# A change to a kernel

A Trainium2 kernel in raw Bass. Each change is traced through the code before it is run; then its result is given, and at the end why.

## The inputs

From the reference program:

~~~python
D_MODEL = 1024
BATCH = 1
SEQ = 128
DEPTH = 1
DEC_BATCH = 1
DEC_SEQ = 512
PAST_LEN = 128
GRID_W = 64
HG_HEADS = 4
HG_DK = 128
HG_DV = 128
HG_CHUNK = 64
DA_HEADS = 4
DA_DQK = 64
DA_DV = 2 * DA_DQK
Q_BLOCK = 128
N_EXPERTS = 16
EC_CAPACITY = 2
D_FF_EXPERT = 1024
ROPE_BASE = 10000.0
EPS = 1e-6
HG_W = HG_HEADS * HG_DK
HG_WV = HG_HEADS * HG_DV
DA_WQK = DA_HEADS * 2 * DA_DQK
DA_WV = DA_HEADS * DA_DV
SPLIT_SIZES = (HG_W, HG_W, HG_W, HG_WV, HG_WV, DA_WQK, DA_WQK, DA_WV, 2 * D_MODEL)
N_IN = sum(SPLIT_SIZES)
kernel_name = 'hybrid_hgrn2_diffattn_ec_moe_diffusion_step'
_drawn_inputs = setup_inputs
def setup_inputs(seed: int = 0) -> dict:
    key = jax.random.key(seed)
    ks = jax.random.split(key, 26)
    def nrm(k, shape, s):
        return jax.random.normal(k, shape, jnp.float32) * s
    D = D_MODEL
    return {
        'x_prompt': nrm(ks[0], (BATCH, SEQ, D), 1.0),
        'x_sample': nrm(ks[1], (DEC_BATCH, DEC_SEQ, D), 1.0),
        'cache_k': nrm(ks[2], (DEC_BATCH, DEPTH, PAST_LEN, DA_HEADS, 2, DA_DQK), 1.0),
        'cache_v': nrm(ks[3], (DEC_BATCH, DEPTH, PAST_LEN, DA_HEADS, DA_DV), 1.0),
        'state_hgrn': nrm(ks[4], (DEC_BATCH, DEPTH, 2, HG_HEADS, HG_DK, HG_DV), 0.5),
        'c': nrm(ks[5], (DEC_BATCH, D), 1.0),
        'c_ctx': nrm(ks[6], (D,), 1.0),
        'norm1_w': 1.0 + nrm(ks[7], (DEPTH, D), 0.02),
        'norm2_w': 1.0 + nrm(ks[8], (DEPTH, D), 0.02),
        'w_mod': nrm(ks[9], (DEPTH, D, 6 * D), 0.5 * D ** -0.5),
        'b_mod': nrm(ks[10], (DEPTH, 6 * D), 0.02),
        'w_in': nrm(ks[11], (DEPTH, D, N_IN), D ** -0.5),
        'b_gate': nrm(ks[12], (DEPTH, 2 * D), 0.02),
        'hgrn_lb_logits': nrm(ks[13], (2, DEPTH + 1, HG_W), 0.1),
        'hgrn_norm_w': 1.0 + nrm(ks[14], (DEPTH, HG_HEADS, HG_DV), 0.02),
        'qk_norm_w': 1.0 + nrm(ks[15], (DEPTH, 2, DA_DQK), 0.02),
        'diff_lambda': nrm(ks[16], (DEPTH, 4, DA_DQK), 0.1),
        'diff_subln_w': 1.0 + nrm(ks[17], (DEPTH, DA_DV), 0.02),
        'w_branch_hgrn': nrm(ks[18], (DEPTH, HG_WV, D), HG_WV ** -0.5),
        'w_branch_attn': nrm(ks[19], (DEPTH, DA_WV, D), DA_WV ** -0.5),
        'w_out': nrm(ks[20], (DEPTH, D, D), D ** -0.5),
        'router_w': nrm(ks[21], (DEPTH, D, N_EXPERTS), D ** -0.5),
        'w_exp_gate': nrm(ks[22], (DEPTH, N_EXPERTS, D, D_FF_EXPERT), D ** -0.5),
        'w_exp_up': nrm(ks[23], (DEPTH, N_EXPERTS, D, D_FF_EXPERT), D ** -0.5),
        'w_exp_down': nrm(ks[24], (DEPTH, N_EXPERTS, D_FF_EXPERT, D), D_FF_EXPERT ** -0.5),
    }
def setup_inputs(seed=0):
    import zlib
    import numpy as np
    out = dict(_drawn_inputs(seed))
    spreads = {}
    factors = {'cache_k': 3.467,
     'cache_v': 2.863,
     'state_hgrn': 8.0,
     'norm1_w': 3.01,
     'norm2_w': 8.0,
     'b_gate': 8.0,
     'hgrn_norm_w': 8.0,
     'qk_norm_w': 2.776,
     'diff_lambda': 7.664,
     'diff_subln_w': 25.076}
    for name, (base, spread) in spreads.items():
        noise = np.random.default_rng([zlib.crc32(name.encode()), seed]).standard_normal(out[name].shape)
        drawn = base * np.exp(spread * noise) if base else spread * noise
        out[name] = jnp.asarray(drawn.astype(out[name].dtype))
    for name, factor in factors.items():
        out[name] = (out[name] * factor).astype(out[name].dtype)
    return out
~~~

## The kernel

This version passes the check below. Parts that the changes do not touch are left out, as marked.

~~~python
from contextlib import ExitStack
import concourse.bass as bass
from concourse import mybir
F32 = mybir.dt.float32
F32R = mybir.dt.float32r
U32 = mybir.dt.uint32
U8 = mybir.dt.uint8
I32 = mybir.dt.int32
ALU = mybir.AluOpType
ACT = mybir.ActivationFunctionType
AX_X = mybir.AxisListType.X
P = 128
D = 1024
KD = D // P
NCTX, NLAT, NPAST = 128, 512, 128
T = NCTX + NLAT
NT = T // P
H = 4
DQK = 64
NE = 16
CAP_LAT, CAP_CTX = 2 * NLAT // NE, 2 * NCTX // NE
CAP = CAP_LAT + CAP_CTX
EPS = 1e-6
SCALE = DQK ** -0.5
LAM_INIT = 0.2
LEVELS = 7
C_HQ, C_FF, C_FB, C_HI, C_HG, C_DQ, C_DK, C_DV, C_GL = (512 * i for i in range(9))
TOK = [C_DQ, C_DK, C_DV, C_HI, C_HG]
K_ID, K_MASK, K_RESET, K_SEL, K_COS, K_SIN = 0, 128, 128 + 14 * 64, 1664, 2048, 2304
K_N = K_SIN + 256
M8 = 14 * 64 // 4
K_COLS = 245
def fused_step(nc, A, outs):
    y_prompt, y_sample, new_k, new_v, new_state = outs
    xn_rows = nc.dram_tensor("xn_rows", (T, D), F32, kind="Internal").ap()
    y_rows = nc.dram_tensor("y_rows", (T, D), F32, kind="Internal").ap()
    gl_raw = nc.dram_tensor("gl_raw", (16, P, T), F32, kind="Internal").ap()
    w_in, w_mod = A["w_in"][0], A["w_mod"][0]
    x_tile = [A["x_prompt"][0]] + [A["x_sample"][0, i * P:(i + 1) * P, :] for i in range(4)]
    with ExitStack() as ctx:
        def sem(name):
            return ctx.enter_context(nc.semaphore(name))
        N_ARENA = 30680
        arena = ctx.enter_context(nc.sbuf_tensor("arena", [P, N_ARENA], F32))[:, :]
        top = [0]
        def take(n):
            a = arena[:, top[0]:top[0] + n]
            top[0] += n
            assert top[0] <= N_ARENA, (top[0], N_ARENA)
            return a
        NRAW = 3
        raw = [take(2048) for _ in range(NRAW)]
        o_x = top[0]
        X = take(12544)
# ... lines 55 to 70 left out
        def late(k, n):
            return rest[:, k - K_RESET:k - K_RESET + n]
# ... lines 73 to 77 left out
        def col(n):
            at[0] += n
            return cols[:, at[0] - n:at[0]]
# ... lines 81 to 112 left out
        def part(base, n):
            return X[:, base:base + n]
# ... lines 115 to 130 left out
        QB = part(11264, 1280).rearrange("p (d t) -> p d t", d=2)
# ... lines 132 to 136 left out
        E = [part(4480, 1280).rearrange("p (d t) -> p d t", d=2), part(5760, 1280).rearrange("p (d t) -> p d t", d=2)]
        KS = [part(b, 1280).rearrange("p (d t) -> p d t", d=2) for b in (7040, 11264)]
        QC = [part(b, 640).rearrange("p (d t) -> p d t", d=2) for b in (8320, 10624)]
        attn = part(8960, 640)
        SC = part(9600, 768).rearrange("p (d j e) -> p d j e", d=2, j=3)
        SO = part(10368, 256).rearrange("p (d e) -> p d e", d=2)
# ... lines 143 to 174 left out
        NRE = 6
# ... lines 176 to 179 left out
        NHL = 3
        Wh = [ctx.enter_context(nc.sbuf_tensor(f"w_hi{s}", [P, 2048], F32R))[:, :] for s in range(NHL)]
        Wl = [ctx.enter_context(nc.sbuf_tensor(f"w_lo{s}", [P, 2048], F32R))[:, :] for s in range(NHL)]
        act_hi = ctx.enter_context(nc.sbuf_tensor("act_hi", [P, KD, T], F32R))[:, :, :]
        act_lo = ctx.enter_context(nc.sbuf_tensor("act_lo", [P, KD, T], F32R))[:, :, :]
        brow = arena[:, o_vso + 2048:o_vso + 2560]
        yq = [v_hg, arena[:, o_vso + 2560:o_vso + 5120].rearrange("p (i n) -> p i n", i=NT)]
        kctx = yq[1][:, 0, :]
        xh, xl = (w[:, 0, :].rearrange("p (k t) -> p k t", k=KD) for w in (act_hi, act_lo))
        ah, al = (w[:, 1, :].rearrange("p (k t) -> p k t", k=KD) for w in (act_hi, act_lo))
        PS = ctx.enter_context(nc.psum_tensor("ps", [P, 4096], F32))[:, :]
        def pair(n):
            return PS[:, 1024 * n:1024 * n + 1024]
        def bank(b):
            return PS[:, 512 * b:512 * b + 512]
        xpsum = pair(3).rearrange("p (k t) -> p k t", k=KD)[:, :, 0:CAP]
        def as2(a):
            return a.rearrange("p (b t) -> p b t", b=2)[:, :, 0:320]
        def halves(a):
            return a.rearrange("p (b t) -> p b t", b=2)
        full = [sem(f"psum_full{n}") for n in range(4)]
        free = [sem(f"psum_free{n}") for n in range(4)]
        ledger = [0] * 4
        USE = {}
        def use(key, pr, units=2, beside=0):
            assert key not in USE
            USE[key] = (pr, ledger[pr] - beside, ledger[pr] + units, units)
            ledger[pr] += units
        PIECES, RAWNO, SPLITNO, RELEASE = [], {}, {}, {}
        def piece(key, srcs, split=True):
            RAWNO[key] = len(PIECES)
            if split:
                SPLITNO[key] = len(SPLITNO)
            PIECES.append((key, srcs, split))
        def rows(w, c0, n, k0, k):
            return w[k0 * P:(k0 + k) * P, c0:c0 + n].rearrange("(k p) n -> p k n", p=P)
        def mod_pieces(j):
            for s in range(2):
                piece(("mod", j, s), [(0, 512, 4, rows(w_mod, 512 * j, 512, 4 * s, 4))], split=False)
        ITER = [(h, i) for h in range(H) for i in range(NT)]
        NI = len(ITER)
        STEPS = []
        for j in range(4):
            mod_pieces(j)
            STEPS.append(("mod", j))
        for i in range(NT):
            STEPS.append(("xT", i))
        STEPS.append(("split",))
        def gl_piece(c):
            piece(("gl", c), [(0, 256, 8, rows(w_in, C_GL + 256 * c, 256, 0, 8))])
        def head_pieces(h):
            piece(("f", h), [(0, 128, 8, rows(w_in, C_FF + 128 * h, 128, 0, 8)), (1024, 128, 8, rows(w_in, C_FB + 128 * h, 128, 0, 8))])
            piece(("q", h), [(0, 128, 8, rows(w_in, C_HQ + 128 * h, 128, 0, 8))])
        def br_piece(b, n):
            w = A[("w_branch_hgrn", "w_branch_attn")[b]][0]
            piece(("br", b, n), [(0, 512, 4, rows(w, 512 * n, 512, 0, 4))])
        def out_piece(n, s):
            piece(("out", n, s), [(0, 512, 4, rows(A["w_out"][0], 512 * n, 512, 4 * s, 4))])
        def split(*key):
            STEPS.append(("sp", key))
        for g in range(5):
            for s in range(2):
                piece(("tok", g, s), [(0, 512, 4, rows(w_in, TOK[g], 512, 4 * s, 4))])
        for c in range(5):
            gl_piece(c)
        head_pieces(0)
        head_pieces(1)
        gl_piece(5)
        head_pieces(2)
        mod_pieces(6)
        gl_piece(6)
        head_pieces(3)
        mod_pieces(7)
        gl_piece(7)
        br_piece(0, 0)
        br_piece(1, 0)
        mod_pieces(8)
        br_piece(0, 1)
        mod_pieces(9)
        mod_pieces(4)
        br_piece(1, 1)
        mod_pieces(5)
        for n in range(2):
            for s in range(2):
                out_piece(n, s)
        order = [k for k, _, sp in PIECES if sp]
        for key in order[0:2]:
            split(*key)
        for n in range(10):
            g, s = n // 2, n % 2
            split(*order[n + 2])
            STEPS.append(("tok", g, s))
            if s == 0 and g in (1, 2):
                STEPS.append(("qkT", g - 1))
        def half(k, pr):
            STEPS.append(("gl", k // 2, k % 2, pr))
        def drain(k):
            STEPS.append(("glv", k // 2, k % 2))
        at_da = {2: ("gl", 2), 6: ("gl", 3), 10: ("gl", 4), 14: ("f", 0), 18: ("q", 0)}
        STEPS.append(("da", -1))
        for n in range(NI + 2):
            STEPS.append(("da", n))
            if 1 <= n - 1 <= 20:
                drain(n - 2)
            if n in at_da:
                split(*at_da[n])
            if 1 <= n <= 20:
                half(n - 1, 3)
        def projections(h):
            return [("pf", h, 0, 0), ("pf", h, 0, 1), ("pf", h, 1, 0), ("pf", h, 1, 1), ("pq", h, 0), ("pq", h, 1)]
        split("f", 1)
        STEPS += projections(0)[0:2] + [("f", 0, 0)] + projections(0)[2:4] + [("f", 0, 1)]
        split("q", 1)
        STEPS += projections(0)[4:6]
        STEPS += [("fa", 0, 0), ("fa", 0, 1), ("q", 0)]
        split("gl", 5)
        STEPS += [("pre", 0), ("diag", 0)]
        LEVEL_SPLITS = {(0, 4): ("f", 2), (0, 6): ("q", 2), (1, 0): ("gl", 6), (1, 4): ("f", 3), (1, 6): ("q", 3), (2, 0): ("gl", 7),
                        (2, 4): ("br", 0, 0), (2, 6): ("br", 1, 0), (3, 0): ("br", 0, 1)}
        for h in range(H):
            todo = projections(h + 1) if h + 1 < H else []
            k0 = 20 + 4 * h
            for lv in range(LEVELS):
                if (h, lv) in LEVEL_SPLITS:
                    split(*LEVEL_SPLITS[h, lv])
                STEPS.append(("lev", h, lv))
                if todo:
                    STEPS.append(todo.pop(0))
                if h + 1 < H and lv in (3, 5):
                    STEPS.append(("f", h + 1, lv // 2 - 1))
                if h + 1 < H and lv in (4, 6):
                    STEPS.append(("fa", h + 1, lv // 2 - 2))
                if lv == 0:
                    if h:
                        STEPS.append(("sq", h - 1))
                        drain(k0 - 1)
                        STEPS.append(("oT", h - 1))
                    STEPS.append(("dattn", h))
            if h + 1 < H:
                half(k0, 1)
            STEPS.append(("prep", h))
            if h + 1 < H:
                drain(k0)
                STEPS.append(("q", h + 1))
            STEPS.append(("mod", 6 + h))
            if h + 1 < H:
                half(k0 + 1, 1)
                drain(k0 + 1)
            STEPS.append(("states", h))
            if h + 1 < H:
                half(k0 + 2, 1)
                drain(k0 + 2)
            STEPS.append(("o", h))
            if h + 1 < H:
                STEPS += [("pre", h + 1), ("diag", h + 1)]
                half(k0 + 3, 0)
            else:
                STEPS += [("mod", 4), ("sq", h), ("oT", h)]
        LATE = [4, 5, 10, 11]
        for c in range(8):
            STEPS.append(("mrg", c))
            if c == 3:
                split("br", 1, 1)
                split("out", 0, 0)
                STEPS.append(("mod", 5))
        for n in range(2):
            for s in range(2):
                if (n, s) == (0, 0):
                    split("out", 0, 1)
                    split("out", 1, 0)
                if (n, s) == (0, 1):
                    split("out", 1, 1)
                STEPS.append(("out", n, s))
        for i in range(NT + 1):
            STEPS.append(("h2T", i))
        for j in LATE[2:]:
            mod_pieces(j)
            STEPS.append(("mod", j))
        STEPS.append(("top",))
        def modpair(j):
            return 3 if 6 <= j < 10 else 2
        for st in STEPS:
# ... lines 362 to 373 left out
            elif k == "xT":
                use(("xT", st[1]), 3)
            elif k in ("tok", "out") and st[2] == 0:
                for i in range(NT):
                    use((k, st[1], i), i // 2, 1, i % 2)
# ... lines 379 to 381 left out
            elif k == "da":
# ... lines 383 to 386 left out
                if 0 <= n < NI:
                    use(("AT", n), 2)
            elif k == "pf" and st[3] == 0:
                use(("f", st[1], st[2]), st[2])
            elif k == "pq" and st[2] == 0:
                use(("q", st[1]), 0)
            elif k == "diag":
# ... lines 394 to 399 left out
            elif k == "states":
# ... lines 401 to 404 left out
                use(("U", h, 1), 2, 1, 1)
            elif k == "gl":
                pr = st[3]
                if pr == 3:
                    use(("gl", st[1], st[2]), pr)
                else:
                    use(("gl", st[1], st[2]), pr, 1, 1)
            elif k == "mrg":
                c = st[1]
# ... lines 414 to 423 left out
        def filled(eng, key):
            eng.wait_ge(full[USE[key][0]], USE[key][2])
        def release(ins, key):
            return ins.then_inc(free[USE[key][0]], USE[key][3])
        def begin(pe, key):
            if USE[key][1]:
                pe.wait_ge(free[USE[key][0]], USE[key][1])
        def wrote(ins, key):
            return ins.then_inc(full[USE[key][0]], USE[key][3])
# ... lines 433 to 469 left out
        count = [0] * NRAW
        for n, (key, srcs, split) in enumerate(PIECES):
            count[n % NRAW] += 16 * len(srcs)
            rawfill[key] = count[n % NRAW]
        modno = {}
        for key, srcs, split in PIECES:
            if not split:
                modno[key] = len(modno) + 1
        used, nw, nr = {}, 0, 0
        for key, _, _ in PIECES:
            k = key[0]
            if k == "mod":
# ... lines 482 to 494 left out
            elif k == "q":
                used[key] = (full[0], USE[key][2])
            elif k == "gl":
                pr, _, made, _ = USE["gl", 2 * key[1] + 1, 1]
                used[key] = (full[pr], made)
            elif k == "br":
                c = 4 * key[2] + 3
                used[key] = (full[USE[("my", c)][0]], USE[("my", c)][2])
        def landed(eng, key):
            eng.wait_ge(s_raw[RAWNO[key] % NRAW], rawfill[key])
        def rawv(key):
            return raw[RAWNO[key] % NRAW]
        def hl(key):
            s = SPLITNO[key] % NHL
            return Wh[s], Wl[s]
        SPLITS = [k for k, _, sp in PIECES if sp]
        assert [st[1] for st in STEPS if st[0] == "sp"] == SPLITS
        def gl_bank(c, b):
            pr = USE["gl", c, b][0]
            return bank(7) if pr == 3 else bank(2 * pr + b)
        oaT = pair(2)[:, 640:640 + P]
        def oa_made(eng, n):
            if n + 2 < NI:
                filled(eng, ("AT", n + 2))
            else:
                eng.wait_ge(s_oaT, n + 3 - NI)
        def width(key):
            return 1024 if key[0] == "q" else 2048
        block = ctx.enter_context(nc.Block())
        @block.sync
        def _(sp):
            small = [
                (ident, A["const"][:, K_ID:K_ID + 128]),
                (rest, A["const"][:, K_RESET:K_N]),
                (cols, A["cols"]),
                (mask32, A["const"][:, K_MASK:K_RESET]),
                (lamv, A["diff_lambda"][0].partition_broadcast(P)),
                (ckT.rearrange("p h t -> p (h t)"), A["ckT"]),
                (cv, A["cache_v"][0, 0].rearrange("t h d -> t (h d)")),
            ]
            for dst, src in small[0:3]:
                sp.dma_start(dst, src).then_inc(s_small, 16)
            def load(n):
                key, srcs, split = PIECES[n]
                if n >= NRAW:
                    old = PIECES[n - NRAW][0]
                    if old in SPLITNO:
                        sp.wait_ge(s_lo, SPLITNO[old] + 1)
                    else:
                        sp.wait_ge(*used[old])
                for off, cols, k, src in srcs:
                    dst = raw[n % NRAW][:, off:off + cols * k].rearrange("p (k n) -> p k n", k=k)
                    sp.dma_start(dst, src).then_inc(s_raw[n % NRAW], 16)
            def load_x(i):
                if i >= 2:
                    filled(sp, ("xT", i - 2))
                sp.dma_start(xt[i % 2], x_tile[i]).then_inc(s_x[i % 2], 16)
            def load_brow(j):
                sp.dma_start((brow11 if j == 11 else brow)[0:1, :], A["b_mod"][0:1, 512 * j:512 * j + 512]).then_inc(s_brow11 if j == 11 else s_brow, 16)
            load(0)
            load(1)
            load_x(0)
            load(2)
            load_x(1)
            for dst, src in small[3:]:
                sp.dma_start(dst, src).then_inc(s_late, 16)
            for n in range(3, 8):
                load(n)
            for i in range(2, NT):
                load_x(i)
            out_at = {"nk": RAWNO[("tok", 3, 1)], "nv": RAWNO[("tok", 4, 1)]}
            for n in range(8, len(PIECES) - 1):
                if n == out_at["nk"]:
                    sp.wait_ge(s_qr, 2 * NT)
                    sp.dma_start(new_k[0, 0].rearrange("t h m d -> t (h m d)"), kctx).then_inc(s_nk, 16)
                    for d in range(2):
                        sp.dma_start(state0[:, d], A["state_hgrn"][0, 0, d].rearrange("h k e -> k h e")).then_inc(s_st0, 16)
                if n == out_at["nv"]:
                    sp.wait_ge(free[USE[("tok", 2, 0)][0]], USE[("tok", 2, 0)][2])
                    sp.dma_start(new_v[0, 0].rearrange("t h d -> t (h d)"), vd[:, 0, :]).then_inc(s_nv, 16)
                if n == RAWNO[("br", 1, 1)]:
                    filled(sp, ("o", H - 1))
                    load_brow(4)
                    for b in range(2):
                        sp.wait_ge(s_gst[b], 16 * 16)
                    for c in range(8):
                        sp.dma_start(gate[:, c::8, :], gl_raw[c::8].rearrange("j p t -> p j t")).then_inc(s_gin[c], 16)
                if n == RAWNO[("out", 0, 0)]:
                    filled(sp, ("g1", 4, 1))
                    load_brow(5)
                load(n)
                old = next((k for k, lag in ((PIECES[n - 3][0], 3), (PIECES[n - 6][0], 6)) if k[0] == "gl" and (k[1] < 5) == (lag == 3)), None)
                if old:
                    for k in range(4 * old[1], 4 * old[1] + 4):
                        sp.wait_ge(free[USE["gl", k // 2, k % 2][0]], USE["gl", k // 2, k % 2][2])
                        sp.dma_start(gl_raw[k // 2, :, 320 * (k % 2):320 * (k % 2) + 320], gst[k % 2]).then_inc(s_gst[k % 2], 16)
                if n == RAWNO[("out", 0, 0)]:
                    sp.wait_ge(s_mg, 8)
                    for i in range(NT):
                        sp.dma_start(x1[:, i, :], x_tile[i]).then_inc(s_x1in, 16)
                    sp.dma_start(router, A["router_w"][0].rearrange("(k p) e -> p k e", p=P)).then_inc(s_x1in, 16)
            filled(sp, ("g1", 5, 1))
            load_brow(10)
            load_brow(11)
            for i in range(NT):
                sp.wait_ge(s_x1, NT + i + 1)
                sp.dma_start(y_rows[i * P:(i + 1) * P, :], x1[:, i, :]).then_inc(s_yrow, 16)
            for i in range(NT):
                sp.wait_ge(s_xn2, i + 1)
                sp.dma_start(xn_rows[i * P:(i + 1) * P, :], xn2[i % 2]).then_inc(s_xrow[i % 2], 16)
            load(len(PIECES) - 1)
            wg, wu, wd = (A[n][0] for n in ("w_exp_gate", "w_exp_up", "w_exp_down"))
            def epiece(w, e, k, slot):
                src = w[bass.ds(e, 1), bass.ts(k, 2 * P), :].rearrange("a (k p) n -> p (a k) n", p=P)
                sp.dma_start(eraw[slot].rearrange("p (k n) -> p k n", k=2), src).then_inc(s_er[slot], 16)
            sp.wait_ge(s_yrow, 16 * NT)
            sp.wait_ge(s_xn2, NT)
            sp.wait_ge(s_sq2, NT)
            for n in range(8):
                if n == NRE - NRAW:
                    sp.wait_ge(s_lo, len(SPLITS))
                    sp.wait_ge(*used[("mod", LATE[-1], 1)])
                if n >= NRE:
                    sp.wait_ge(s_el, n - NRE + 1)
                epiece(wg if n < 4 else wu, 0, n % 4, n % NRE)
            with sp.Fori(1, NE) as e:
                for j in range(12):
                    sp.wait_ge(s_el, e * 12 + (j - 4 - NRE + 1))
                    if j < 4:
                        epiece(wg, e, j, (j + 2) % NRE)
                    elif j < 8:
                        epiece(wu, e, j - 4, (j + 2) % NRE)
                    else:
                        epiece(wd, e - 1, j - 8, (j + 2) % NRE)
            for j in range(4):
                sp.wait_ge(s_el, 188 + j - NRE + 1)
                epiece(wd, NE - 1, j, (188 + j) % NRE)
            sp.wait_ge(s_scat, 16 * NE)
            sp.dma_start(y_prompt[0], y_rows[0:NCTX, :]).then_inc(s_yout, 16)
            sp.dma_start(y_sample[0], y_rows[NCTX:T, :]).then_inc(s_yout, 16)
            sp.wait_ge(s_nk, 16)
            sp.wait_ge(s_nv, 16)
            sp.wait_ge(s_st, 16 * H)
            sp.wait_ge(s_yout, 32)
        @block.gpsimd
        def _(pool):
            g = nc.gpsimd
            chain = [0]
            def link(ins):
                chain[0] += 1
                ins.then_inc(s_pool, 1)
                pool.wait_ge(s_pool, chain[0])
            g.memset(negh, -0.5).then_inc(s_neg, 1)
            pool.wait_ge(s_neg, 1)
            def rroot(out, ss, n, sig, w):
                link(g.tensor_scalar(out, ss, 1.0 / n, EPS, ALU.mult, ALU.add))
                g.tensor_tensor(out, out, negh[:, 0:w], ALU.pow).then_inc(sig, 1)
# ... lines 652 to 674 left out
            def fetch():
                g.indirect_dma_start(out=xg[0:CAP, :], out_offset=None, in_=xn_rows,
                                     in_offset=bass.IndirectOffsetOnAxis(ap=icur[0:CAP, 0:1], axis=0)).then_inc(s_gath, 16)
            def gather(e):
                pool.wait_ge(s_xgT, e)
                g.tensor_copy(icur[0:CAP, 0:1], iT[0:CAP, bass.ds(e, 1)]).then_inc(s_icp, 1)
                pool.wait_ge(s_icp, e + 1)
                pool.sem_inc(s_go, 1)
                fetch()
            def scatter(e):
                g.tensor_copy(iscat[0:CAP, 0:1], iT[0:CAP, bass.ds(e, 1)]).then_inc(s_icq, 1)
                pool.wait_ge(s_icq, e + 1)
                pool.wait_ge(s_y, e + 1)
                pool.sem_inc(s_go, 1)
                g.indirect_dma_start(out=y_rows, out_offset=bass.IndirectOffsetOnAxis(ap=iscat[0:CAP, 0:1], axis=0),
                                     in_=ye[0:CAP, :], in_offset=None, compute_op=ALU.add).then_inc(s_scat, 16)
                pool.wait_ge(s_scat, 16 * e + 16)
            g.tensor_copy(icur[0:CAP, 0:1], iT[0:CAP, 0:1]).then_inc(s_icp, 1)
# ... lines 693 to 702 left out
        def _(act):
# ... lines 704 to 706 left out
            def square_x(t):
                act.wait_ge(s_x[t % 2], 16 * (t // 2 + 1))
                if t:
                    act.wait_ge(s_sq1, t)
                a.activation(sq1, xt[t % 2], ACT.Square, accum_out=ss1[:, t:t + 1]).then_inc(s_sq1, 1)
# ... lines 712 to 714 left out
            def hi(key):
                n, w = SPLITNO[key], width(key)
                landed(act, key)
                if n >= NHL:
                    act.wait_ge(*used[SPLITS[n - NHL]])
                a.activation(hl(key)[0][:, 0:w], rawv(key)[:, 0:w], ACT.Copy).then_inc(s_hi, 1)
            def evac(dst, key, func=ACT.Copy, src=None, **kw):
                filled(act, key)
                release(a.activation(dst, src, func, **kw), key)
            def da_exp(n):
                h, i = ITER[n]
                nk = 640 if i else 128
                act.wait_ge(s_nm, n + 1)
                for m in range(2):
                    filled(act, ("s", n, m))
                    release(a.activation(pm[n % 2][m][:, 0:nk], pair(m)[:, 0:nk], ACT.Exp, scale=SCALE,
                                         bias=nm[n % 2][:, m:m + 1], accum_out=zz[n % 2][:, m:m + 1]), ("s", n, m))
            for n, st in enumerate(STEPS):
# ... lines 733 to 744 left out
                elif k == "xT":
# ... lines 746 to 748 left out
                    if i + 2 < NT:
                        square_x(i + 2)
                elif k == "tok" and st[2] == 1:
                    g = st[1]
                    for i in range(NT):
# ... lines 754 to 796 left out
                elif k == "f":
                    h, d = st[1], st[2]
                    if h and d == 0:
                        act.wait_ge(s_scan, h)
                        filled(act, ("diag", h - 1))
# ... lines 802 to 832 left out
                elif k == "glv":
                    _, c, b = st
                    if c:
                        act.wait_ge(s_gst[b], 16 * c)
                    filled(act, ("gl", c, b))
                    release(a.activation(gst[b], gl_bank(c, b)[:, 0:320], ACT.Identity, bias=bgate[:, c:c + 1]), ("gl", c, b))
                elif k == "mrg":
                    if st[1] == 0:
                        filled(act, ("gl", 15, 1))
                        act.wait_ge(free[3], USE["oT", H - 1][2])
                        for c in range(8):
# ... lines 844 to 863 left out
            def xhi(e):
                act.wait_ge(s_xgf, e + 1)
                a.activation(xh, xgt3, ACT.Copy).then_inc(s_xgh, 1)
            def ahi(e):
                act.wait_ge(s_aT, e + 1)
                a.activation(ah, xpsum, ACT.Copy).then_inc(s_ahi, 1)
            def silu(e):
                act.wait_ge(s_eu, e * 12)
                act.wait_ge(s_aT, e)
                a.activation(aa[0:CAP, :], pair(0)[0:CAP, :], ACT.Silu).then_inc(s_silu, 1)
            def body(e, last=False):
                for j in range(12):
                    ehi_at(e, j)
                    if j == 3:
                        ahi(e - 1)
                    if j == 7:
                        silu(e)
                    if j == 10 and not last:
                        xhi(e + 1)
            def ehi_at(e, j):
                act.wait_ge(s_er[(j + 2) % NRE], (e * 2 + (j - 4) // 6 + 1) * 16)
                act.wait_ge(s_eu, e * 12 + (j - 6))
                a.activation(Wh[(j + 2) % NHL], eraw[(j + 2) % NRE], ACT.Copy).then_inc(s_eh, 1)
# ... lines 887 to 906 left out
        def _(dve):
            v = nc.vector
            chain = [0]
            def link(ins):
                chain[0] += 1
                ins.then_inc(s_v, 1)
                dve.wait_ge(s_v, chain[0])
            count = {}
            def own(sig):
                count[sig.name] = count.get(sig.name, 0) + 1
                dve.wait_ge(sig, count[sig.name])
            def read(key):
                dve.wait_ge(free[USE[key][0]], USE[key][2])
            def lo(key):
                n, w = SPLITNO[key], width(key)
                dve.wait_ge(s_hi, n + 1)
                h_, l_ = hl(key)
                v.tensor_tensor(l_[:, 0:w], rawv(key)[:, 0:w], h_[:, 0:w].bitcast(F32), ALU.subtract).then_inc(s_lo, 1)
            def norm_x(t):
                dve.wait_ge(s_r1, t + 1)
                v.tensor_scalar(xt[t % 2], xt[t % 2], rs1[:, t:t + 1], None, ALU.mult).then_inc(s_xn, 1)
                own(s_xn)
            def norm_x2(t):
                dve.wait_ge(s_r2, t + 1)
                if t >= 2:
                    dve.wait_ge(s_xrow[t % 2], 16 * (t // 2))
                v.tensor_scalar(xn2[t % 2], x1[:, t, :], rs2[:, t:t + 1], None, ALU.mult).then_inc(s_xn2, 1)
                own(s_xn2)
            def sum_q(g, i):
                dve.wait_ge(s_sqq, 5 * g + i + 1)
                v.tensor_reduce(ssq[:, 5 * g + i, :], sqq.rearrange("p (g e) -> p g e", g=8), AX_X, ALU.add).then_inc(s_rdq, 1)
                own(s_rdq)
# ... lines 939 to 963 left out
            def da_max(n):
                nk = 640 if ITER[n][1] else 128
                for m in range(2):
                    filled(dve, ("s", n, m))
                    link(v.tensor_reduce(mx[:, m:m + 1], pair(m)[:, 0:nk], AX_X, ALU.max))
                v.tensor_scalar(nm[n % 2], mx, -SCALE, None, ALU.mult).then_inc(s_nm, 1)
                own(s_nm)
            def da_comb(n):
                nk = 640 if ITER[n][1] else 128
                dve.wait_ge(free[1], USE[("s", n, 1)][2])
                dve.wait_ge(free[0], USE[("s", n, 0)][2])
                z, r = zz[n % 2], rz[n % 3]
                link(v.reciprocal(r, z))
                link(v.scalar_tensor_tensor(out=mix, in0=r[:, 1:2], scalar=z[:, 0:1], in1=lam[:, 0:1], op0=ALU.mult, op1=ALU.mult))
                p0, p1 = (q[:, 0:nk] for q in pm[n % 2])
                v.scalar_tensor_tensor(out=p0, in0=p1, scalar=mix, in1=p0, op0=ALU.mult, op1=ALU.add).then_inc(s_A, 1)
                own(s_A)
            def da_norm(n):
                dve.wait_ge(s_ro, n + 1)
                if n:
                    oa_made(dve, n - 1)
                v.tensor_scalar(onb, bank(6)[:, 0:P], rso, rz[n % 3][:, 0:1], ALU.mult, ALU.mult).then_inc(s_onb, 1)
                own(s_onb)
            def blocks(a, lv):
                return a.rearrange("p (g b) -> p g b", b=128 >> lv)
            def part_of(a, lv, second):
                half = 64 >> lv
                b = blocks(a, lv)
                return b[:, :, half:2 * half] if second else b[:, :, 0:half]
            def sub(h, lv):
                half = 64 >> lv
                e = E[lv % 2]
                shape = [P, NT * 64 // half, half]
                f, b = blocks(bb[:, 0, :], lv), blocks(bb[:, 1, :], lv)
                rf = f[:, :, half - 1:half].broadcast_to(shape)
                rb = b[:, :, half:half + 1].broadcast_to(shape)
                link(v.tensor_tensor(part_of(e[:, 0, :], lv, 1), f[:, :, half:2 * half], rf, ALU.subtract))
                link(v.tensor_tensor(part_of(e[:, 0, :], lv, 0), rf, f[:, :, 0:half], ALU.subtract))
                link(v.tensor_tensor(part_of(e[:, 1, :], lv, 0), b[:, :, 0:half], rb, ALU.subtract))
                v.tensor_tensor(part_of(e[:, 1, :], lv, 1), rb, b[:, :, half:2 * half], ALU.subtract).then_inc(s_sub, 1)
                own(s_sub)
            def place(h, lv):
                nb, half = 1 << lv, 64 >> lv
                for d in range(2):
                    filled(dve, ("lev", h, lv, d))
                    out = attn.rearrange("p (c g b) -> p c g b", c=NT, g=nb)
                    out = out[:, :, :, half:2 * half] if d == 0 else out[:, :, :, 0:half]
                    msk = masks[:, d, lv, :].rearrange("p (c g j) -> p c g j", c=1, g=nb).broadcast_to([P, NT, nb, half])
                    src = bank(4 + 2 * (lv % 2) + d)[:, 0:320].rearrange("p (c g j) -> p c g j", c=NT, g=nb)
                    release(v.copy_predicated(out, msk, src), ("lev", h, lv, d))
                    read(("lev", h, lv, d))
# ... lines 1015 to 1027 left out
            for n, st in enumerate(STEPS):
                k = st[0]
                if k == "sp":
                    lo(st[1])
                elif k == "mod" and st[1] not in LATE:
                    j = st[1]
                    filled(dve, ("modcol", j))
# ... lines 1035 to 1043 left out
                elif k == "xT":
# ... lines 1045 to 1061 left out
                    own(s_hl)
                elif k == "tok" and st[2] == 1 and st[1] < 2:
                    g = st[1]
                    for i in range(NT + 1):
# ... lines 1066 to 1069 left out
                elif k == "da":
                    n_ = st[1]
                    if n_ == -1:
                        v.tensor_scalar(subln8, subln, 1.0 - LAM_INIT, None, ALU.mult).then_inc(s_tbl, 1)
                        own(s_tbl)
                        da_max(0)
# ... lines 1076 to 1118 left out
                elif k == "lev":
# ... lines 1120 to 1123 left out
                    if lv >= 2:
                        filled(dve, ("lev", h, lv - 2, 1))
                    elif lv == 1 and h:
                        filled(dve, ("oT", h - 1))
                    half = 64 >> lv
# ... lines 1129 to 1159 left out
                elif k == "states":
# ... lines 1161 to 1163 left out
                    for d in range(2):
                        filled(dve, ("U", h, d))
                        U = bank(4 + d).rearrange("p (s e) -> p s e", s=4)
                        v.tensor_copy(SO[:, d, :], U[:, 0, :]).then_inc(s_so, 1)
                        own(s_so)
                        for j in range(3):
                            c = 1 + j if d == 0 else 4 - j
                            at = P * c + (P - 1 if d == 0 else 0)
                            old = state0[:, d, h, :] if j == 0 else SC[:, d, j - 1, :]
                            ins = v.scalar_tensor_tensor(out=SC[:, d, j, :], in0=old, scalar=E[1][:, d, at:at + 1], in1=U[:, 1 + j, :],
                                                         op0=ALU.mult, op1=ALU.add)
                            if j < 2:
# ... lines 1176 to 1191 left out
                elif k == "mrg":
# ... lines 1193 to 1213 left out
                    if c == 7:
                        for q in range(8):
# ... lines 1216 to 1218 left out
                            own(s_mgl)
                elif k == "out" and st[2] == 1:
                    nh = st[1]
                    if nh == 0:
# ... lines 1223 to 1264 left out
                elif k == "top":
# ... lines 1266 to 1275 left out
                    link(v.tensor_copy(idxf[0:NE, 0:CAP], idxu[0:NE, 0:CAP]))
                    v.tensor_scalar(idxf[0:NE, 0:CAP_LAT], idxf[0:NE, 0:CAP_LAT], float(NCTX), None, ALU.add).then_inc(s_gi, 1)
                    own(s_gi)
                    filled(dve, ("gi",))
# ... lines 1280 to 1286 left out
            def elo(sl, ready, slot):
                dve.wait_ge(s_eh, ready)
                v.tensor_tensor(Wl[sl], eraw[slot], Wh[sl].bitcast(F32), ALU.subtract).then_inc(s_el, 1)
            def xmod(e):
                dve.wait_ge(s_xgT, e + 1)
                v.tensor_tensor(xgt3, xpsum, A2f, ALU.mult).then_inc(s_xgm, 1)
                dve.wait_ge(s_xgm, e + 1)
                v.tensor_tensor(xgt3, xgt3, B2f, ALU.add).then_inc(s_xgf, 1)
                dve.wait_ge(s_xgf, e + 1)
            def xlo(e):
                dve.wait_ge(s_xgh, e + 1)
                v.tensor_tensor(xl, xgt3, xh.bitcast(F32), ALU.subtract).then_inc(s_xgl, 1)
            def hidden(e, up_made):
                dve.wait_ge(s_silu, e + 1)
                dve.wait_ge(s_eu, up_made)
                v.tensor_tensor(aa[0:CAP, :], aa[0:CAP, :], pair(1)[0:CAP, :], ALU.mult).then_inc(s_a, 1)
            def alo(e):
                dve.wait_ge(s_ahi, e + 1)
                v.tensor_tensor(al, xpsum, ah.bitcast(F32), ALU.subtract).then_inc(s_alo, 1)
            def yout(e, first=False):
                dve.wait_ge(s_eu, min(e * 12 + 20, 12 * NE) if isinstance(e, int) else e * 12 + 20)
                if not first:
                    dve.wait_ge(s_scat, 16 * e)
                v.scalar_tensor_tensor(out=ye[0:CAP, :], in0=pair(2)[0:CAP, :], scalar=gT[0:CAP, bass.ds(e, 1)], in1=G2[0:CAP, :],
                                       op0=ALU.mult, op1=ALU.mult).then_inc(s_y, 1)
            def body(e, first=False, second=False, last=False):
                for j in range(12):
                    elo((j + 2) % NHL, e * 12 + (j - 3), (j + 2) % NRE)
                    if j == 3:
                        alo(e - 1)
                    if j == 4 and not first:
                        yout(e - 2, first=second)
                    if j == 9 and not last:
                        xmod(e + 1)
                    if j == 10:
# ... lines 1322 to 1345 left out
        def _(pe):
            t = nc.tensor
            def mm3(out, s, m, start, stop):
                (sh, sl), (mh, ml) = s, m
                t.matmul(out, sh, mh, start=start, stop=False)
                t.matmul(out, sh, ml, start=False, stop=False)
                return t.matmul(out, sl, mh, start=False, stop=stop)
            def both(key, k):
                a, b = hl(key)
                return [w[:, 0:width(key)].rearrange("p (k n) -> p k n", k=k) for w in (a, b)]
            def rows_group(kind, g, s):
# ... lines 1357 to 1359 left out
                for i in range(NT):
                    if s == 0:
                        begin(pe, (kind, g, i))
                    for kk in range(4):
                        kt = 4 * s + kk
                        if kind == "out" and g == 0 and i == 0:
                            pe.wait_ge(s_mgl, kt + 1)
                        tok = slice(P * i, P * i + P)
# ... lines 1368 to 1372 left out
            def columns(pr, wh, wl, a0, nk):
                for b in range(2):
                    ins = column_half(pr, b, wh, wl, a0, nk)
                return ins
            def column_half(pr, b, wh, wl, a0, nk):
                tok = slice(320 * b, 320 * b + 320)
                for kk in range(nk):
                    ins = mm3(bank(2 * pr + b)[:, 0:320], (wh[:, kk, :], wl[:, kk, :]),
                              (act_hi[:, a0 + kk, tok], act_lo[:, a0 + kk, tok]), kk == 0, kk == nk - 1)
                return ins
            def scores(n):
                h, i = ITER[n]
                for m in range(2):
                    r = slice(64 * m, 64 * m + 64)
                    begin(pe, ("s", n, m))
                    q = qT[r, h, P * i:P * i + P]
                    if i == 0:
                        ins = t.matmul(pair(m)[:, 0:P], q, kT[r, h, 0:P], start=True, stop=True)
                    else:
                        t.matmul(pair(m)[:, 0:512], q, kT[r, h, P:T], start=True, stop=True)
                        ins = t.matmul(pair(m)[:, 512:640], q, ckT[r, h, :], start=True, stop=True)
                    wrote(ins, ("s", n, m))
            pe.wait_ge(s_small, 48)
            for n, st in enumerate(STEPS):
# ... lines 1397 to 1530 left out
                elif k == "o":
# ... lines 1532 to 1536 left out
                    for c in range(NT):
                        tok = slice(P * c, P * c + P)
                        ins = t.matmul(pair(3)[:, tok], attn[:, tok], v_hg[:, c, hs], start=True, stop=c == 0)
                        if c:
                            for d in range(2):
                                j = c - 1 if d == 0 else 4 - c
                                S = state0[:, d, h, :] if j == 0 else SC[:, d, j - 1, :]
                                ins = t.matmul(pair(3)[:, tok], QB[:, d, tok], S, start=False, stop=d == 1)
                    wrote(ins, ("o", h))
                elif k == "oT":
# ... lines 1547 to 1551 left out
                    wrote(ins, ("oT", h))
                elif k == "gl":
                    _, c, b, _ = st
                    key = ("gl", c // 2)
                    pe.wait_ge(s_lo, SPLITNO[key] + 1)
                    wh, wl = (w[:, :, P * (c % 2):P * (c % 2) + P] for w in both(key, 8))
                    begin(pe, ("gl", c, b))
                    tok = slice(320 * b, 320 * b + 320)
                    for kk in range(8):
                        ins = mm3(gl_bank(c, b)[:, 0:320], (wh[:, kk, :], wl[:, kk, :]), (act_hi[:, kk, tok], act_lo[:, kk, tok]), kk == 0, kk == 7)
                    wrote(ins, ("gl", c, b))
                elif k == "mrg":
                    c = st[1]
                    for b in range(2):
                        if c == 0:
                            pe.wait_ge(s_otl, 4 * b + 4)
                        key = ("br", b, c // 4)
                        pe.wait_ge(s_lo, SPLITNO[key] + 1)
                        wh, wl = (w[:, :, P * (c % 4):P * (c % 4) + P] for w in both(key, 4))
# ... lines 1571 to 1602 left out
            def turn_x(e, first=False):
                pe.wait_ge(s_gath, (e + 1) * 16)
                for q in range(KD):
                    ins = t.transpose(pair(3)[:, P * q:P * q + CAP], xg[0:CAP, P * q:P * q + P], ident[0:CAP, 0:CAP])
                ins.then_inc(s_xgT, 1)
            def piece_mm(pr, ready, sl, hi_, lo_, j):
                pe.wait_ge(s_el, ready)
                wh, wl = (w[sl].rearrange("p (k n) -> p k n", k=2) for w in (Wh, Wl))
                for kk in range(2):
                    kt = 2 * j + kk
                    for b in range(2):
                        cs = slice(512 * b, 512 * b + 512)
                        ins = mm3(bank(2 * pr + b)[0:CAP, :], (hi_[:, kt, :], lo_[:, kt, :]), (wh[:, kk, cs], wl[:, kk, cs]), kt == 0, kt == 7)
                ins.then_inc(s_eu, 1)
            def turn_a(e):
                pe.wait_ge(s_a, e + 1)
                for q in range(KD):
                    ins = t.transpose(pair(3)[:, P * q:P * q + CAP], aa[0:CAP, P * q:P * q + P], ident[0:CAP, 0:CAP])
                ins.then_inc(s_aT, 1)
            def body(e, first=False, last=False):
                for j in range(12):
# ... lines 1624 to 1626 left out
                    if j == 4:
                        pe.wait_ge(s_a, e)
                    if j == 6 and not last:
                        pe.wait_ge(s_alo, e)
                        turn_x(e + 1)
# ... lines 1632 to 1658 left out
_INS = ['x_prompt', 'x_sample', 'cache_v', 'state_hgrn', 'w_mod', 'b_mod', 'w_in', 'diff_lambda', 'w_branch_hgrn', 'w_branch_attn', 'w_out', 'router_w', 'w_exp_gate', 'w_exp_up', 'w_exp_down']
_OUTS = [((1, 128, 1024), 'float32'), ((1, 512, 1024), 'float32'), ((1, 1, 128, 4, 2, 64), 'float32'),
         ((1, 1, 128, 4, 128), 'float32'), ((1, 1, 2, 4, 128, 128), 'float32')]
def tables():
# ... lines 1663 to 1677 left out
    tok = np.arange(NLAT)
    ang = np.stack([(tok // 64).astype(np.float32)[:, None] * f, (tok % 64).astype(np.float32)[:, None] * f], 1)
    co, si = np.cos(ang), np.sin(ang)
    co = np.stack([co, co], 2).reshape(4, P, 64)
# ... lines 1682 to 1689 left out
def columns_of(x):
    import numpy as np
    def by_p(a, k):
        return np.moveaxis(a.reshape(-1, k, P), 2, 0)
    parts = [by_p(x["norm1_w"], 8), by_p(x["norm2_w"], 8),
             np.stack([by_p(x["c_ctx"], 8)[:, 0], by_p(x["c"], 8)[:, 0]], 2),
             by_p(x["b_mod"], 48), by_p(x["b_gate"], 16), x["hgrn_norm_w"][0].T, x["diff_subln_w"].T,
             by_p(x["hgrn_lb_logits"], 4), np.broadcast_to(x["qk_norm_w"].reshape(1, 128), (P, 128))]
    return np.ascontiguousarray(np.concatenate([a.reshape(P, -1) for a in parts], 1))
def kernel(**inputs):
# ... lines 1700 to 1705 left out
    for name in _INS:
        a = _np.ascontiguousarray(inputs[name])
        arrays[f"in_{name}_dram"] = a
        A[name] = nc.dram_tensor(f"in_{name}_dram", a.shape, _mybir.dt.from_np(a.dtype), kind="ExternalInput").ap()
# ... lines 1710 to 1712 left out
    for name, a in laid.items():
        arrays[name + "_dram"] = a
        A[name] = nc.dram_tensor(name + "_dram", a.shape, F32, kind="ExternalInput").ap()
    outs = []
    for i, (shape, dtype) in enumerate(_OUTS):
        dt = _mybir.dt.from_np(_np.dtype(dtype))
        outs.append(nc.dram_tensor(f"out_{i}_dram", shape, dt, kind="ExternalOutput").ap())
# ... lines 1720 to 1723 left out
~~~

## The check

Each version is built for the chip and then run in the instruction-level simulator with its race detector on. The run must end, and the outputs must be finite and agree with the reference within bounds. A version can fail by a data race, a semaphore race, a deadlock, NaN or inf, wrong values, a read of memory that it has not written, or a refusal by the build. The simulator fills memory that was never written with NaN and refuses most reads of bytes that still belong to an earlier tile.

## Change 1, to the kernel above

~~~diff
--- before.py
+++ after.py
@@ -244,16 +244,14 @@
             gl_piece(c)
         head_pieces(0)
         head_pieces(1)
-        gl_piece(5)
-        head_pieces(2)
-        mod_pieces(6)
-        gl_piece(6)
-        head_pieces(3)
-        mod_pieces(7)
+        for h in range(H - 2):
+            gl_piece(5 + h)
+            mod_pieces(6 + h)
+            head_pieces(2 + h)
         gl_piece(7)
+        mod_pieces(8)
         br_piece(0, 0)
         br_piece(1, 0)
-        mod_pieces(8)
         br_piece(0, 1)
         mod_pieces(9)
         mod_pieces(4)
@@ -279,12 +277,11 @@
         STEPS.append(("da", -1))
         for n in range(NI + 2):
             STEPS.append(("da", n))
-            if 1 <= n - 1 <= 20:
-                drain(n - 2)
             if n in at_da:
                 split(*at_da[n])
             if 1 <= n <= 20:
                 half(n - 1, 3)
+                drain(n - 1)
         def projections(h):
             return [("pf", h, 0, 0), ("pf", h, 0, 1), ("pf", h, 1, 0), ("pf", h, 1, 1), ("pq", h, 0), ("pq", h, 1)]
         split("f", 1)
@@ -294,8 +291,8 @@
         STEPS += [("fa", 0, 0), ("fa", 0, 1), ("q", 0)]
         split("gl", 5)
         STEPS += [("pre", 0), ("diag", 0)]
-        LEVEL_SPLITS = {(0, 4): ("f", 2), (0, 6): ("q", 2), (1, 0): ("gl", 6), (1, 4): ("f", 3), (1, 6): ("q", 3), (2, 0): ("gl", 7),
-                        (2, 4): ("br", 0, 0), (2, 6): ("br", 1, 0), (3, 0): ("br", 0, 1)}
+        LEVEL_SPLITS = {(1, 0): ("f", 2), (1, 2): ("q", 2), (1, 5): ("gl", 6), (2, 0): ("f", 3), (2, 2): ("q", 3), (2, 5): ("gl", 7),
+                        (3, 0): ("br", 0, 0), (3, 2): ("br", 1, 0), (3, 4): ("br", 0, 1)}
         for h in range(H):
             todo = projections(h + 1) if h + 1 < H else []
             k0 = 20 + 4 * h
@@ -583,7 +580,7 @@
                     filled(sp, ("g1", 4, 1))
                     load_brow(5)
                 load(n)
-                old = next((k for k, lag in ((PIECES[n - 3][0], 3), (PIECES[n - 6][0], 6)) if k[0] == "gl" and (k[1] < 5) == (lag == 3)), None)
+                old = next((k for k, lag in ((PIECES[n - 3][0], 3), (PIECES[n - 5][0], 5)) if k[0] == "gl" and (k[1] < 5) == (lag == 3)), None)
                 if old:
                     for k in range(4 * old[1], 4 * old[1] + 4):
                         sp.wait_ge(free[USE["gl", k // 2, k % 2][0]], USE["gl", k // 2, k % 2][2])
~~~

### Trace

1. The diff, hunk by hunk.
   - Hunk 1: `PIECES` order. New: gl5, mod6, f2, q2, gl6, mod7, f3, q3, gl7, mod8, br(0,0), br(1,0), br(0,1), mod9. It touches raw slots (n % 3), `s_raw` totals and `SPLITNO`.
   - Hunk 2: `drain(n - 2)` after `da` n becomes `drain(n - 1)` after `half(n - 1, 3)`. It touches bank 7, `gst`, `free[3]`, `full[3]`, `s_gst`.
   - Hunk 3: `LEVEL_SPLITS` positions, on ACT (`hi`) and DVE (`lo`).
   - Hunk 4: the sync queue's store lag for gl5 to gl7 goes from 6 to 5.

2. Piece numbers by hand. mod0-3 are 0..7, tok 8..17, gl0-4 18..22, f0 23, q0 24, f1 25, q1 26. Then gl5 27, mod6 28-29, f2 30, q2 31, gl6 32, mod7 33-34, f3 35, q3 36, gl7 37, mod8 38-39, br00 40, br10 41, br01 42, mod9 43-44, mod4 45-46, br11 47, mod5 48-49, out 50..53, and mod10, mod11 at 54..57. The count is 58, as before, and every mod pair keeps its relative order (6, 7, 8, 9, 4, 5), so `modno` gives each its old number.

3. Does `assert [st[1] for st in STEPS if st[0] == "sp"] == SPLITS` hold? The STEPS side is f1, q1, gl5, then f2, q2, gl6 in head 1, f3, q3, gl7 in head 2, br00, br10, br01 in head 3, br11, out. The pieces with `split` true come in that same order, so the build check is met.

4. Is each split ahead of its first use? `projections(2)` are popped from level (1,0): f2 is split before `lev`, and `pf` follows. `pq` pops at levels 4 and 5; q2 is split at level 2. gl6 is split at (1,5), and its first half is `half(24, 1)` after the levels. Head 2 repeats this with f3, q3, gl7. br00, br10, br01 are first used in `mrg`. All three kinds are in time.

5. Can `hi` wait for something later than itself? Split indices: f1 17, q1 18, gl5 19, f2 20, q2 21, gl6 22, f3 23, q3 24, gl7 25, br00 26, br10 27, br01 28. `act.wait_ge(*used[SPLITS[n - NHL]])` makes f2 wait f1 (projected in head 0), q2 wait q1 (head 0), gl6 wait gl5 (`half(23, 0)`, end of head 0), f3 wait f2 (head 1), q3 wait q2, gl7 wait gl6 (`half(27, 0)`, end of head 1), br00 wait f3, br10 wait q3, br01 wait gl7 (`half(31, 0)`, end of head 2). Each awaited matmul lies in an earlier step, and it also guards the reuse of the `Wh`/`Wl` slot.

6. Can the sync queue block on something that needs a later load? `load(n)` waits for piece n-3.
   - 28 waits f1 split, 29 q1 split, 30 gl5 split: all before head 0's levels.
   - 31 and 32 wait mod6 used, a step of head 0 whose pieces 28, 29 landed early. q2 is wanted at (1,2), gl6 at (1,5).
   - 33 waits f2 split (1,0), 34 q2 split (1,2); mod7 runs after head 1's prep. 35 waits gl6 split (1,5); f3 is wanted at (2,0).
   - 36, 37 wait mod7; q3 wanted at (2,2), gl7 at (2,5).
   - 38, 39 wait f3 and q3 splits; mod8 runs later in head 2. 40 waits gl7 split; 41, 42 wait mod8; wanted at (3,0), (3,2), (3,4).
   - 43, 44, 45 wait br00, br10, br01 splits, all before mod9 and mod4; 46 waits mod9,0 and 47 mod9,1.

   No cycle in the loads alone.

7. The stores inserted between loads are the riskier part. With lag 5, gl5 (27) is stored after `load(32)`, gl6 after `load(37)`, gl7 after `load(42)`. The other arm matches gl0-4 at n = 21..25 only. The question is whether `act.wait_ge(s_gst[b], 16 * c)` waits for a store that sits behind a load needing that same ACT.
   - `drain(22)` is c=11, b=0: it needs 176, so eleven stores, the last k=20, behind `load(32)`, which needs only mod6. The step order is mod6, half 21, drain 21, states, half 22, drain 22. mod6 comes first.
   - `drain(26)` needs k=24's store, behind `load(37)`, which needs mod7, again before it; 33 to 35 need f2, q2, gl6 split, all done by (1,5).
   - `drain(30)` needs k=28's store, behind `load(42)`, needing mod8, and 40 needing gl7 split at (2,5). Done.
   - The last store of each group waits for k=23, 27, 31, drained at the next head's level 0. The loads behind them (33, 38, 43) are wanted only by mod7, mod8, mod9, later. f3 (35) is wanted at (2,0), after `drain(23)` at (1,0).

8. The attention phase. `half(k)` begins with `begin(pe, ("gl", c, b))`, which waits for the drain of k-1. At trip n=1: half 0, drain 0. At n=10: `split gl4`, half 9, drain 9. At n=20: half 19, drain 19; n=21 has neither. The k range stays 0..19. Bank 7 is written after the previous drain's release and read after `filled(act, ("gl", c, b))`, so no bank conflict; `bank(6)` is another bank.

9. Do the `gst` waits hold there? Drain 2 needs store 0, behind `load(21)`, which waits gl0's split in the tok phase. Drain 10 needs store 8, behind `load(23)`, waiting gl2's split at da 2. Drain 14 needs store 12, behind `load(24)`, gl3 at da 6. Drain 18 needs store 16, behind `load(25)`, gl4 at da 10. Each is earlier. f0 at da 14 needs `load(23)`, hence stores 4..7, drained by da 8; q0 at da 18 needs stores 8..11, drained by da 12.

10. Could ACT waiting sooner for half n-1 cross with PE's `da` n waiting for ACT's `da` n+1? The PE and ACT bodies of `da` are left out. The printed helpers fit a step-by-step order: `scores(n+1)` needs the release in `da_exp(n)`, and `da_comb(n)` needs that same release. Neither of these reaches forward. The first `gst` write is one step earlier; `gst`'s definition is left out, though ACT there follows `da_exp(1)`'s `s_nm` wait.

11. Waits that move with the splits: ACT, for one, loses the f1/q1 waits at (0,4), (0,6), and DVE the `s_hi` waits behind them. The `KS` and `QC` buffers keep `filled(dve, ("lev", h, lv - 2, 1))`, and PSUM reads keep their own `filled`. Raw reuse after a split piece stays under `s_lo`, which follows `s_hi`, so both readers are finished. No new operand or shape appears.

12. Weighing: no cycle or unordered access follows from the printed lines. The riskiest new access is ACT's `gst` write at `drain(22)`, closed by `s_gst[0]` at 176 with k=20's store behind mod6 only. The residual doubt is the unseen `da` bodies and `gst` placement. The expected result is a pass.

Verdict before the run: it passes the check (chance of passing: 86 in 100).

### Result

The version passed the check.

## Why change 1 passed

A near version deadlocked:

~~~text
DeadlockException: Deadlock detected!
simulate(): machine quiescent with 32 timeline(s) still parked — deadlock:
  core 0 I-1264: parked on SemWait { wait: SyncWait { sync_type: semaphore, id: 196, ant_name: Some("s_gst0"), wait_mode: sem_ge_imm, wait_value: Some(176), wait_reg: None }, receive_overhead_ns: 4 }
  core 0 I-180: parked on SemWait { wait: SyncWait { sync_type: semaphore, id: 114, ant_name: Some("s_lo"), wait_mode: sem_ge_imm, wait_value: Some(21), wait_reg: None }, receive_overhead_ns: 0 }
[cut]
~~~

From that version to this one:

~~~diff
--- before.py
+++ after.py
@@ -581,5 +581,5 @@
                     load_brow(5)
                 load(n)
-                old = next((k for k, lag in ((PIECES[n - 3][0], 3), (PIECES[n - 6][0], 6)) if k[0] == "gl" and (k[1] < 5) == (lag == 3)), None)
+                old = next((k for k, lag in ((PIECES[n - 3][0], 3), (PIECES[n - 5][0], 5)) if k[0] == "gl" and (k[1] < 5) == (lag == 3)), None)
                 if old:
                     for k in range(4 * old[1], 4 * old[1] + 4):
~~~

The easiest break was in the stores of `gst`. Before writing `gst[0]`, `drain(22)` (c = 11, b = 0) executes `act.wait_ge(s_gst[b], 16 * c)`, a wait for 176: eleven stores, the last for k = 20. The sync queue issues that store in program order after a load, so the load must not need a later ACT step.

With lag 5, the gl5 stores (piece 27) follow `load(32)`, which waits for piece 29, a mod6 half. Step `("mod", 6)` precedes `drain(22)`. gl6 and gl7 repeat this behind `load(37)` and `load(42)`, held by mod7 and mod8.

The near version differs only in using `PIECES[n - 6]`. Its gl5 stores follow `load(33)`, which waits for piece 30, f2, through `sp.wait_ge(s_lo, SPLITNO[old] + 1)`, that is 21. f2 is split at `(1, 0)`, and its ACT copy sits behind `drain(22)`. The message shows both waits: `s_gst0` at 176 and `s_lo` at 21; the message does not name the engines, but ACT and the sync queue are likely.

In the earlier kernel lag 6 also meant `load(33)`, but piece 30 was then mod6. The order of these waits comes from the code; the message, which is cut, shows two parked waits that fit the cycle.

The trace in hindsight. Step 7 decided it: it derived 176, eleven stores, k = 20 and `load(32)` behind mod6, which is the place the near version breaks. Step 8 says `begin` "waits for the drain of k-1"; at k = 0 there is no k-1, so there that wait concerns an earlier user of pair 3. The conclusion stands. Step 1 lists `SPLITNO` among the things hunk 1 touches, but only `mod` pieces move past the split pieces, so every `SPLITNO` value stays as it was. Step 10 rested on left-out `da` bodies and on an unprinted `gst` placement; the pass settles both for the simulator run. No second fault was named. On a chip: not run.

To carry over. When the load order is changed and stores are queued a fixed number of loads later, recompute which piece each store's preceding load waits for, and check that its consumer comes before the step that waits on the store.
